# A change to a kernel

A Trainium2 kernel in Tile. Each change is traced through the code before it is run; then its result is given, and at the end why.

## The inputs

From the reference program:

~~~python
D_MODEL = 1024
BATCH = 1
SEQ = 512
DEPTH = 1
MEM_LEN = 256
EPS = 1e-6
MLA_HEADS = 8
MLA_NOPE = 64
MLA_ROPE = 32
MLA_V = 64
MLA_Q_RANK = 384
MLA_KV_RANK = 256
ROPE_THETA = 10000.0
Q_BLOCK = 128
ML_HEADS = 8
ML_DK = 64
ML_DV = 64
ML_CHUNK = 64
CONV_WIDTH = 5
MEM_HEADS = 4
MEM_HEAD_DIM = 128
MLA_WIDTH = MLA_HEADS * MLA_V
ML_WIDTH = ML_HEADS * ML_DV
MEM_WIDTH = MEM_HEADS * MEM_HEAD_DIM
N_BRANCH = 3
BRANCH_WIDTH = 512
N_ML_GATES = 4 * ML_HEADS
N_IN = N_BRANCH * D_MODEL + MLA_Q_RANK + MLA_KV_RANK + MLA_ROPE + 3 * ML_WIDTH + N_ML_GATES + MEM_WIDTH
D_FF = -(-8 * D_MODEL // (3 * 256)) * 256
kernel_name = "hybrid_mla_mlstm_memory_gated_block"
~~~

The reference program's inputs, by name, type and shape:

~~~text
x: float32 [1, 512, 1024]
mem: float32 [1, 256, 1024]
positions: int32 [1, 512]
g_mix: float32 [1, 1024]
w_in: float32 [1, 1024, 5824]
mla_g_q: float32 [1, 384]
mla_g_kv: float32 [1, 256]
mla_w_uq: float32 [1, 384, 8, 96]
mla_w_uk: float32 [1, 256, 8, 64]
mla_w_uv: float32 [1, 256, 8, 64]
ml_conv_w: float32 [1, 5, 512]
ml_w_q: float32 [1, 8, 64, 64]
ml_w_k: float32 [1, 8, 64, 64]
ml_gate_bias: float32 [1, 4, 8]
ml_g_head: float32 [1, 512]
mem_g: float32 [1, 1024]
mem_w_kv: float32 [1, 1024, 1024]
w_branch: float32 [1, 3, 512, 1024]
w_out: float32 [1, 1024, 1024]
g_ffn: float32 [1, 1024]
w_ffn_gate: float32 [1, 1024, 2816]
w_ffn_up: float32 [1, 1024, 2816]
w_ffn_down: float32 [1, 2816, 1024]
g_final: float32 [1024]
~~~

## The kernel

This version passes the check below.

~~~python
from contextlib import ExitStack
from itertools import chain
import numpy as np
import concourse.bass as bass
import concourse.tile as tile
from concourse import mybir
from concourse.masks import make_identity
from concourse._compat import with_exitstack
F32 = mybir.dt.float32
F32R = mybir.dt.float32r
I32 = mybir.dt.int32
AF = mybir.ActivationFunctionType
ALU = mybir.AluOpType
AX = mybir.AxisListType
PSUM = bass.MemoryType.PSUM
P = 128
S = 512
NT = S // P
D = 1024
KD = D // P
DFF = 2816
NF = DFF // P
MEM = 256
NMT = MEM // P
QR = 384
KVR = 256
EPS = 1e-6
MLA_SCALE = 96 ** -0.5
MEM_SCALE = 128 ** -0.5
NEG = -1.0e30
MAGIC = 12582912.0
TWO_PI = 2.0 * np.pi
def _parts(value, bits, count):
    out = []
    rest = np.longdouble(value)
    for _ in range(count):
        m, e = np.frexp(float(rest))
        q = np.floor(m * 2.0 ** bits) / 2.0 ** bits * 2.0 ** int(e)
        out.append(float(q))
        rest = rest - np.longdouble(q)
    return out
_LPI = np.longdouble("6.283185307179586476925286766559005768")
BIG_PARTS = _parts(_LPI * 4096, 7, 7)
PI_PARTS = _parts(_LPI, 12, 3)
@with_exitstack
def block_kernel(ctx, tc, x, mem, pos, inv, g_mix, mem_g, g_ffn, g_final, g_q, g_kv, gate_bias,
                 g_head, conv_w, w_zt, w_kt, w_vm, w_uq, w_uk, w_uv, w_qk,
                 w_br, w_out, w_fg, w_fu, w_fd, out):
    nc = tc.nc
    mm = nc.tensor.matmul
    V = nc.vector
    A = nc.scalar
    const = ctx.enter_context(tc.tile_pool(name="const", bufs=1))
    stage = ctx.enter_context(tc.tile_pool(name="stage", bufs=1))
    ident = const.tile([P, P], F32, name="ident")
    make_identity(nc, ident)
    mhalf = const.tile([P, 32], F32, name="mhalf")
    nc.gpsimd.memset(mhalf, -0.5)
    ones = const.tile([P, P], F32, name="ones")
    nc.gpsimd.memset(ones, 1.0)
    def bcast_rows(t, src):
        nc.gpsimd.dma_start(out=t, in_=src.partition_broadcast(P))
    def split(hi, lo, src, scale=None):
        if scale is None:
            A.activation(hi, src, AF.Copy)
            V.tensor_tensor(out=lo, in0=src, in1=hi, op=ALU.subtract)
        else:
            A.activation(hi, src, AF.Copy, scale=scale)
            V.scalar_tensor_tensor(out=lo, in0=src, scalar=scale, in1=hi, op0=ALU.mult, op1=ALU.subtract)
    def wload(src, n=1024, raw=None, into=None):
        if raw is None:
            raw = stage.tile([P, 1024], F32, name="raw", tag="raw", bufs=2)[:, :n]
            nc.sync.dma_start(out=raw, in_=src)
        hi, lo = into or [stage.tile([P, 1024], F32R, name=nm, tag=nm, bufs=3)[:, :n] for nm in ("w_hi", "w_lo")]
        split(hi, lo, raw)
        return hi, lo
    def mm3(ps, terms, start=True, stop=True):
        n = len(terms)
        for i, (wh, wl, ah, al) in enumerate(terms):
            mm(ps, wh, ah, start=start and i == 0, stop=False)
            mm(ps, wh, al, start=False, stop=False)
            mm(ps, wl, ah, start=False, stop=stop and i == n - 1)
    def bank(pool):
        return pool.tile([P, 512], F32, name=pool.name, tag=pool.name)
    def rsqrt_mean(pool, ss, n, count, tag):
        v = pool.tile([P, n], F32, name=f"{tag}_v", tag=f"{tag}_v", bufs=2)
        V.tensor_scalar(out=v, in0=ss, scalar1=1.0 / count, scalar2=EPS, op0=ALU.mult, op1=ALU.add)
        r = pool.tile([P, n], F32, name=f"{tag}_r", tag=f"{tag}_r", bufs=2)
        nc.gpsimd.tensor_tensor(out=r, in0=v, in1=mhalf[:, :n], op=ALU.pow)
        return r
    def transpose_split(pp, src, nk, hi, lo, t):
        for k0 in range(0, nk, 4):
            n = min(4, nk - k0)
            tp = pp.tile([P, 512], F32, name=pp.name, tag=pp.name)
            for k in range(n):
                nc.tensor.transpose(tp[:, k * P:(k + 1) * P], src[:, (k0 + k) * P:(k0 + k + 1) * P], ident)
            tv = tp[:, :n * P].rearrange("p (k c) -> p k c", k=n)
            split(hi[:, k0:k0 + n, t * P:(t + 1) * P], lo[:, k0:k0 + n, t * P:(t + 1) * P], tv)
    with ExitStack() as mix:
        base = tc.alloc_tile_pool(name="base", bufs=1, side="right")
        pg = tc.alloc_tile_pool(name="pg", bufs=2, space=PSUM)
        psc = tc.alloc_tile_pool(name="psc", bufs=2, space=PSUM)
        ptp = tc.alloc_tile_pool(name="ptp", bufs=2, space=PSUM)
        ppv = tc.alloc_tile_pool(name="ppv", bufs=2, space=PSUM)
        h_hi = base.tile([P, KD, S], F32R, name="h_hi")
        h_lo = base.tile([P, KD, S], F32R, name="h_lo")
        kraw = base.tile([64, S], F32, name="kraw")
        cs = base.tile([P, NT, 64], F32, name="cs")
        ccol = base.tile([P, NT, 2, 32], F32, name="ccol")
        em = base.tile([P, NT, 2, 32], F32, name="em")
        convw = base.tile([P, 4, 5], F32, name="convw")
        gh2 = base.tile([P, 4], F32, name="gh2")
        bias_t = base.tile([P, 1], F32, name="bias_t")
        gq_t = base.tile([P, 3], F32, name="gq_t")
        gkv_t = base.tile([P, 2], F32, name="gkv_t")
        dpool = ctx.enter_context(tc.tile_pool(name="dpool", bufs=1, space=bass.MemoryType.DRAM))
        a_dr = dpool.tile([8, NT, 640], F32, name="a_dr")
        def gemm_t(ps, wh, wl, nk, ah, al, w0=0):
            mm3(ps, [(wh[:, w0 + k * P:w0 + (k + 1) * P], wl[:, w0 + k * P:w0 + (k + 1) * P],
                      ah[:, k], al[:, k]) for k in range(nk)])
        Z_MISC, Z_ML, Z_CKV, Z_CQ, Z_GATE = 4, 5, 17, 19, 22
        def z_tile(idx):
            wh, wl = wload(w_zt[idx])
            ps = bank(pg)
            gemm_t(ps, wh, wl, KD, h_hi, h_lo)
            return ps
        def alloc_o(pool, name):
            return (pool.tile([P, 4, S], F32R, name=f"{name}_hi", tag="o_hi"),
                    pool.tile([P, 4, S], F32R, name=f"{name}_lo", tag="o_lo"))
        def gate(order, m, th):
            A.activation(th, z_tile(Z_GATE + order * 8 + m), AF.Tanh, scale=0.5)
            return th
        def gates(order, held):
            tiles = [o1.tile([P, 4, S], F32, name=f"th_{tag}", tag=tag) for tag in ("o_hi", "o_lo")]
            for m in range(KD):
                held[m] = gate(order, m, tiles[m // 4][:, m % 4])
                yield
        def merge_branch(order, b, o_hi, o_lo, ths):
            def gate_step(m):
                if m < KD and m not in ths:
                    ths[m] = gate(order, m, gpool.tile([P, S], F32, name="th", tag="th", bufs=3))
                    yield
            yield from gate_step(0)
            for m in range(KD):
                yield from gate_step(m + 1)
                if m % 2 == 0:
                    wb = wload(w_br[b, m // 2])
                th = ths.pop(m)
                pj = bank(pg)
                gemm_t(pj, wb[0], wb[1], 4, o_hi, o_lo, w0=(m % 2) * 512)
                if order == 0:
                    V.scalar_tensor_tensor(out=merged[:, m], in0=th, scalar=1.0, in1=pj, op0=ALU.add, op1=ALU.mult)
                else:
                    V.scalar_tensor_tensor(out=th, in0=th, scalar=1.0, in1=pj, op0=ALU.add, op1=ALU.mult)
                    nc.gpsimd.tensor_tensor(out=merged[:, m], in0=merged[:, m], in1=th, op=ALU.add)
                if order == 2:
                    split(mg_hi[:, m], mg_lo[:, m], merged[:, m], scale=0.5)
                yield
        o0 = tc.alloc_tile_pool(name="o0", bufs=1, side="right")
        mp = tc.alloc_tile_pool(name="memp", bufs=1, side="right")
        k_hi = mp.tile([P, 4, MEM], F32R, name="k_hi")
        k_lo = mp.tile([P, 4, MEM], F32R, name="k_lo")
        v_hi = mp.tile([P, NMT, 512], F32R, name="v_hi")
        v_lo = mp.tile([P, NMT, 512], F32R, name="v_lo")
        lf = tc.alloc_tile_pool(name="mlf", bufs=1)
        vhs, kls = [], []
        for i in range(2):
            vh = lf.tile([P, NT, 2, 66], F32R, name=f"vh{i}")
            vhs.append(vh)
            kls.append([lf.tile([P, S], F32R, name=f"klo{i}{u}") for u in range(2)])
        up = lf.tile([P, S + 4], F32, name="up")
        def prepare():
            for dst, src in ((bias_t, gate_bias), (convw, conv_w), (gh2, g_head), (gq_t, g_q), (gkv_t, g_kv)):
                nc.sync.dma_start(out=dst, in_=src)
            V.tensor_scalar(out=gh2, in0=gh2, scalar1=0.5, scalar2=None, op0=ALU.mult)
            nc.gpsimd.memset(up, 0.0)
            for i in range(2):
                nc.gpsimd.memset(vhs[i].rearrange("p t h c -> p (t h) c")[:, :, 64:66].bitcast(F32), 1.0)
                nc.gpsimd.memset(kls[i][0][64:128].bitcast(F32), 0.0)
                nc.gpsimd.memset(kls[i][1][0:64].bitcast(F32), 0.0)
        fronts = {}
        def front(pr):
            klo, vh = kls[pr % 2], vhs[pr % 2]
            ps = z_tile(Z_ML + 3 * pr)
            A.activation(up[:, 2:2 + S], ps, AF.Copy)
            acc = lf.tile([P, S], F32, name="acc", tag="acc", bufs=1)
            V.tensor_scalar(out=acc, in0=up[:, 0:S], scalar1=convw[:, pr, 0:1], scalar2=None, op0=ALU.mult)
            for j in range(1, 5):
                V.scalar_tensor_tensor(out=acc, in0=up[:, j:j + S], scalar=convw[:, pr, j:j + 1], in1=acc,
                                       op0=ALU.mult, op1=ALU.add)
            yield
            ps = z_tile(Z_ML + 3 * pr + 1)
            vt = lf.tile([P, S], F32, name="vt", tag="vt", bufs=1)
            A.activation(vt, ps, AF.Copy)
            tp = bank(ptp)
            for t in range(NT):
                nc.tensor.transpose(tp[:, t * P:(t + 1) * P], vt[:, t * P:(t + 1) * P], ident)
            vl = lf.tile([P, NT, 2, 64], F32R, name="vl", tag="vl", bufs=2)
            split(vh[:, :, :, 0:64], vl, tp.rearrange("p (t h c) -> p t h c", t=NT, h=2))
            th = lf.tile([P, S], F32, name="cth", tag="cth", bufs=1)
            A.activation(th, acc, AF.Tanh, scale=0.5)
            V.scalar_tensor_tensor(out=acc, in0=th, scalar=1.0, in1=acc, op0=ALU.add, op1=ALU.mult)
            c_hi = lf.tile([P, S], F32R, name="c_hi", tag="c_hi", bufs=1)
            c_lo = lf.tile([P, S], F32R, name="c_lo", tag="c_lo", bufs=1)
            split(c_hi, c_lo, acc, scale=0.5)
            wh, wl = wload(w_qk[pr], n=256)
            psq = bank(psc)
            mm3(psq, [(wh[:, 0:P], wl[:, 0:P], c_hi, c_lo)])
            psk = bank(psc)
            mm3(psk, [(wh[:, P:2 * P], wl[:, P:2 * P], c_hi, c_lo)])
            qs_, kh_ = [], []
            for u in range(2):
                own = slice(u * 64, (u + 1) * 64)
                oth = slice((1 - u) * 64, (2 - u) * 64)
                q2 = lf.tile([P, S], F32R, name="q2", tag=f"q2{u}", bufs=2)
                k2 = lf.tile([P, S], F32R, name="k2", tag=f"k2{u}", bufs=2)
                A.activation(q2[own], psq[own], AF.Copy)
                V.tensor_tensor(out=q2[oth], in0=psq[own], in1=q2[own], op=ALU.subtract)
                A.activation(k2[own], psk[own], AF.Copy, scale=0.125)
                A.activation(k2[oth], psk[own], AF.Copy, scale=0.125)
                V.scalar_tensor_tensor(out=klo[u][own], in0=psk[own], scalar=0.125, in1=k2[own],
                                       op0=ALU.mult, op1=ALU.subtract)
                qs_.append(q2)
                kh_.append(k2)
            yield
            ps = z_tile(Z_ML + 3 * pr + 2)
            tho = lf.tile([P, S], F32, name="tho", tag="tho", bufs=2)
            A.activation(tho, ps, AF.Tanh, scale=0.5)
            fronts[pr] = (qs_, kh_, klo, vh, vl, tho)
            yield
        with tc.tile_pool(name="xp", bufs=1) as xp:
            mt_hi = xp.tile([P, KD, MEM], F32R, name="mt_hi")
            mt_lo = xp.tile([P, KD, MEM], F32R, name="mt_lo")
            gx_t = xp.tile([P, KD], F32, name="gx_t")
            mg_t = xp.tile([P, KD], F32, name="mg_t")
            def load_x(src, t, eng):
                xt = xp.tile([P, D], F32, name="xt", tag="xt", bufs=6)
                eng.dma_start(out=xt, in_=src[t * P:(t + 1) * P, :])
                return xt
            nc.scalar.dma_start(out=mg_t, in_=mem_g)
            nc.scalar.dma_start(out=gx_t, in_=g_mix)
            mxs = [load_x(mem, t, nc.sync) for t in range(NMT)]
            wvs = [wload(w_vm[c]) for c in range(2)]
            raws, xs = {}, []
            for c in range(2, 4):
                raws[c] = xp.tile([P, 1024], F32, name=f"vraw{c}")
                nc.sync.dma_start(out=raws[c], in_=w_vm[c])
                xs.append(load_x(x, c - 2, nc.sync))
            xs += [load_x(x, t, nc.sync) for t in range(2, NT)]
            for k0 in range(0, KD, 2):
                tp = bank(ptp if k0 % 4 else pg)
                for k in range(2):
                    for t in range(NMT):
                        c0 = k * MEM + t * P
                        nc.tensor.transpose(tp[:, c0:c0 + P], mxs[t][:, (k0 + k) * P:(k0 + k + 1) * P], ident)
                for k in range(2):
                    split(mt_hi[:, k0 + k], mt_lo[:, k0 + k], tp[:, k * MEM:(k + 1) * MEM], scale=mg_t[:, k0 + k:k0 + k + 1])
            rm = xp.tile([P, NMT], F32, name="rm")
            for t in range(NMT):
                junk = xp.tile([P, D], F32, name="junk", tag="junk", bufs=1)
                ss = xp.tile([P, 1], F32, name="ss", tag="ss", bufs=2)
                A.activation(junk, mxs[t], AF.Square, accum_out=ss)
                V.tensor_copy(rm[:, t:t + 1], rsqrt_mean(xp, ss, 1, D, "n"))
            for t in range(NT):
                junk = xp.tile([P, D], F32, name="junk", tag="junk", bufs=1)
                ss = xp.tile([P, 1], F32, name="ss", tag="ss", bufs=2)
                A.activation(junk, xs[t], AF.Square, accum_out=ss)
                r = rsqrt_mean(xp, ss, 1, D, "n")
                if t % 2:
                    A.activation(xs[t], xs[t], AF.Copy, scale=r)
                else:
                    V.tensor_scalar(out=xs[t], in0=xs[t], scalar1=r, scalar2=None, op0=ALU.mult)
            vps = [bank(psc) for _ in range(NMT)]
            for c in range(4):
                wh, wl = wvs[c] if c < 2 else wload(w_vm[c], raw=raws[c])
                for t in range(NMT):
                    ts = slice(t * P, (t + 1) * P)
                    mm3(vps[t], [(mt_hi[:, 2 * c + k, ts], mt_lo[:, 2 * c + k, ts],
                                  wh[:, k * 512:(k + 1) * 512], wl[:, k * 512:(k + 1) * 512]) for k in range(2)],
                        start=c == 0, stop=c == 3)
            rbc = xp.tile([P, MEM], F32, name="rbc")
            tp = bank(pg)
            for t in range(NMT):
                rb = xp.tile([P, P], F32, name="rb", tag="rb", bufs=2)
                V.tensor_scalar(out=rb, in0=ones, scalar1=rm[:, t:t + 1], scalar2=None, op0=ALU.mult)
                nc.tensor.transpose(tp[:, t * P:(t + 1) * P], rb, ident)
            A.activation(rbc, tp[:, :MEM], AF.Copy)
            for t in range(NMT):
                split(v_hi[:, t], v_lo[:, t], vps[t], scale=rm[:, t:t + 1])
            for h in range(4):
                for k in (2 * h, 2 * h + 1):
                    tp = bank(ptp)
                    for t in range(NT):
                        nc.tensor.transpose(tp[:, t * P:(t + 1) * P], xs[t][:, k * P:(k + 1) * P], ident)
                    split(h_hi[:, k], h_lo[:, k], tp, scale=gx_t[:, k:k + 1])
                wh, wl = wload(w_kt[h])
                ps = bank(pg)
                gemm_t(ps[:, :MEM], wh, wl, KD, mt_hi, mt_lo)
                kf = xp.tile([P, MEM], F32, name="kf", tag="kf", bufs=2)
                V.tensor_tensor(out=kf, in0=ps[:, :MEM], in1=rbc, op=ALU.mult)
                split(k_hi[:, h], k_lo[:, h], kf)
            prepare()
        def gate_chain():
            fp = mq
            G, F = slice(64, 96), slice(96, 128)
            t1 = fp.tile([P, S], F32, name="t1")
            t2 = fp.tile([P, S], F32, name="t2")
            t3 = fp.tile([P, S], F32, name="t3")
            gi = fp.tile([P, S], F32, name="gi")
            ps = z_tile(Z_MISC)
            A.activation(kraw, ps[0:64], AF.Copy)
            V.tensor_scalar(out=gi[64:128], in0=ps[64:128], scalar1=bias_t[64:128], scalar2=None, op0=ALU.add)
            yield
            V.scalar_tensor_tensor(out=t1[F], in0=gi[F], scalar=-1.0, in1=gi[F], op0=ALU.mult, op1=ALU.max)
            A.activation(t1[F], t1[F], AF.Exp, scale=-1.0)
            V.tensor_scalar(out=t2[F], in0=t1[F], scalar1=1.0, scalar2=None, op0=ALU.add)
            A.activation(t3[F], t2[F], AF.Ln)
            V.scalar_tensor_tensor(out=t2[F], in0=t2[F], scalar=-1.0, in1=t1[F], op0=ALU.add, op1=ALU.subtract)
            V.tensor_tensor(out=t3[F], in0=t3[F], in1=t2[F], op=ALU.subtract)
            lg, zero = t1, t2
            V.scalar_tensor_tensor(out=lg[G], in0=gi[F], scalar=0.0, in1=t3[F], op0=ALU.min, op1=ALU.subtract)
            nc.gpsimd.memset(zero[G], 0.0)
            yield
            for d in range(2):
                rev = slice(None, None, -1 if d else 1)
                mrow = fp.tile([P, S], F32, name="mrow", tag="mrow", bufs=1)
                V.tensor_tensor_scan(out=mrow[G, rev], data0=lg[G, rev], data1=gi[G, rev],
                                     initial=NEG, op0=ALU.add, op1=ALU.max)
                crow = fp.tile([P, S], F32, name="crow", tag="crow", bufs=1)
                hs = slice(64 + 8 * d, 72 + 8 * d)
                for j in range(NT):
                    js = slice(j * P, (j + 1) * P)
                    r0, r1 = (0, (j + 1) * P) if d else (j * P, S)
                    nf = S - j * P
                    c0, c1 = (nf, 640) if d else (0, nf)
                    brel = fp.tile([P, S], F32, name="brel", tag="brel", bufs=2)
                    bv = brel[:, r0:r1]
                    V.tensor_tensor_scan(out=bv[G, rev], data0=lg[:, r0:r1][G, rev], data1=zero[G, 0:r1 - r0],
                                         initial=0.0, op0=ALU.add, op1=ALU.add)
                    V.tensor_tensor(out=crow[G, js], in0=gi[G, js], in1=brel[G, js], op=ALU.subtract)
                    V.tensor_tensor(out=bv[G], in0=bv[G], in1=mrow[G, r0:r1], op=ALU.subtract)
                    nc.gpsimd.dma_start(out=a_dr[:, j, c0:c1], in_=brel[hs, r0:r1])
                    if j % 2:
                        yield
                for src, dst in ((crow, ccol), (mrow, em)):
                    tp = bank(ptp)
                    for t in range(NT):
                        nc.tensor.transpose(tp[:, t * 32:(t + 1) * 32], src[G, t * P:(t + 1) * P], ident[G, G])
                    tv = tp[:, :NT * 32].rearrange("p (t r) -> p t r", t=NT)
                    if src is crow:
                        A.activation(dst[:, :, d], tv, AF.Copy)
                    else:
                        A.activation(dst[:, :, d], tv, AF.Exp, scale=-1.0)
                yield
        om_hi, om_lo = alloc_o(o0, "om")
        def rope_angles():
            pos_i = mq.tile([P, NT], I32, name="pos_i")
            nc.gpsimd.dma_start(out=pos_i, in_=pos)
            inv_b = mq.tile([P, 16], F32, name="inv_b")
            bcast_rows(inv_b, inv)
            pos_f = mq.tile([P, NT], F32, name="pos_f")
            V.tensor_copy(pos_f, pos_i)
            def small(name):
                return mq.tile([P, NT, 16], F32, name=name)
            ang = small("ang")
            V.tensor_tensor(out=ang, in0=pos_f.unsqueeze(2).to_broadcast([P, NT, 16]),
                            in1=inv_b.unsqueeze(1).to_broadcast([P, NT, 16]), op=ALU.mult)
            def nearest(dst, src, c):
                V.tensor_scalar(out=dst, in0=src, scalar1=c, scalar2=MAGIC, op0=ALU.mult, op1=ALU.add)
                V.tensor_scalar(out=dst, in0=dst, scalar1=-MAGIC, scalar2=None, op0=ALU.add)
            def take(dst, k, c, src):
                V.scalar_tensor_tensor(out=dst, in0=k, scalar=-c, in1=src, op0=ALU.mult, op1=ALU.add)
            kh, kl, r_, t_ = small("kh"), small("kl"), small("r_"), small("t_")
            nearest(kh, ang, float(1.0 / (4096 * TWO_PI)))
            take(r_, kh, BIG_PARTS[0], ang)
            take(r_, kh, BIG_PARTS[1], r_)
            take(r_, kh, BIG_PARTS[2], r_)
            take(t_, kh, BIG_PARTS[3], r_)
            take(t_, kh, BIG_PARTS[4], t_)
            nearest(kl, t_, float(1.0 / TWO_PI))
            take(r_, kl, PI_PARTS[0], r_)
            take(r_, kh, BIG_PARTS[3], r_)
            take(r_, kh, BIG_PARTS[4], r_)
            take(r_, kl, PI_PARTS[1], r_)
            take(r_, kh, BIG_PARTS[5], r_)
            take(r_, kh, BIG_PARTS[6], r_)
            take(r_, kl, PI_PARTS[2], r_)
            nearest(kl, r_, float(1.0 / TWO_PI))
            for c in PI_PARTS:
                take(r_, kl, c, r_)
            V.tensor_scalar(out=r_, in0=r_, scalar1=3.1415925, scalar2=-3.1415925, op0=ALU.min, op1=ALU.max)
            V.scalar_tensor_tensor(out=t_, in0=r_, scalar=-1.0, in1=r_, op0=ALU.mult, op1=ALU.max)
            half_pi = mq.tile([P, 1], F32, name="half_pi")
            nc.gpsimd.memset(half_pi, float(np.pi / 2))
            c2, s2 = cs[:, :, 0:32], cs[:, :, 32:64]
            for u in range(2):
                A.activation(c2[:, :, u * 16:(u + 1) * 16], t_, AF.Sin, bias=half_pi, scale=-1.0)
            A.activation(s2[:, :, 0:16], r_, AF.Sin, scale=-1.0)
            A.activation(s2[:, :, 16:32], r_, AF.Sin)
            yield
        def mem_units():
            pss = {0: z_tile(0)}
            for h in range(4):
                q_hi = mq.tile([P, S], F32R, name="q_hi", tag="q_hi", bufs=2)
                q_lo = mq.tile([P, S], F32R, name="q_lo", tag="q_lo", bufs=2)
                split(q_hi, q_lo, pss[h], scale=MEM_SCALE)
                if h < 3:
                    pss[h + 1] = z_tile(h + 1)
                pt_hi = mq.tile([P, NMT, S], F32R, name="pt_hi", tag="pt_hi", bufs=1)
                pt_lo = mq.tile([P, NMT, S], F32R, name="pt_lo", tag="pt_lo", bufs=1)
                for half in range(2):
                    pn = []
                    for q in range(2):
                        qs = slice((2 * half + q) * P, (2 * half + q + 1) * P)
                        sc = bank(psc)
                        mm3(sc[:, :MEM], [(q_hi[:, qs], q_lo[:, qs], k_hi[:, h], k_lo[:, h])])
                        pn.append(softmax_rows(nc, mq, sc[:, :MEM], MEM, 4))
                    tp = bank(ptp)
                    for mt in range(NMT):
                        for q in range(2):
                            nc.tensor.transpose(tp[:, mt * 256 + q * P:mt * 256 + (q + 1) * P],
                                                pn[q][:, mt * P:(mt + 1) * P], ident)
                    hs = slice(half * 256, (half + 1) * 256)
                    split(pt_hi[:, :, hs], pt_lo[:, :, hs], tp.rearrange("p (m c) -> p m c", m=NMT))
                    if half == 0:
                        yield
                pv = bank(ppv)
                mm3(pv, [(v_hi[:, mt, h * P:(h + 1) * P], v_lo[:, mt, h * P:(h + 1) * P], pt_hi[:, mt], pt_lo[:, mt])
                         for mt in range(NMT)])
                split(om_hi[:, h], om_lo[:, h], pv)
                yield
        def head(pr, u, hn):
            qs_, kh_, klo, vh, vl, _ = fronts[pr]
            h = 2 * pr + u
            pvs = [bank(ppv) for _ in range(2)]
            st = {}
            def make(j):
                e = lp.tile([P, 640], F32, name="e", tag="e", bufs=3)
                nc.sync.dma_start(out=e, in_=a_dr[h, j].partition_broadcast(P))
                sc = bank(psc)
                js = slice(j * P, (j + 1) * P)
                mm(sc, kh_[u][:, js], qs_[u], start=True, stop=False)
                mm(sc, klo[u][:, js], qs_[u], start=False, stop=True)
                nf = S - j * P
                for d, c0, n, t0 in ((0, 0, nf, j * P), (1, nf, (j + 1) * P, 0)):
                    row = d * 8 + h
                    A.activation(e[:, c0:c0 + n], e[:, c0:c0 + n], AF.Exp, bias=ccol[:, j, d, row:row + 1])
                    dg = e[:, 0:P] if d == 0 else e[:, 640 - P:640]
                    sgn = 1 if d == 0 else -1
                    nc.gpsimd.affine_select(out=dg, in_=dg, pattern=[[sgn, P]], compare_op=ALU.is_ge,
                                            fill=0.0, base=0, channel_multiplier=-sgn)
                    V.tensor_tensor(out=e[:, c0:c0 + n], in0=e[:, c0:c0 + n], in1=sc[:, t0:t0 + n], op=ALU.mult)
                s_hi = lp.tile([P, 640], F32R, name="s_hi", tag="s_hi", bufs=2)
                s_lo = lp.tile([P, 640], F32R, name="s_lo", tag="s_lo", bufs=2)
                split(s_hi, s_lo, e)
                st[j] = (s_hi, s_lo, nf)
            def use(j, d, first, last):
                s_hi, s_lo, nf = st[j]
                c0, n, t0 = (0, nf, j * P) if d == 0 else (nf, (j + 1) * P, 0)
                pv = pvs[d]
                mm(pv[0:66, t0:t0 + n], vh[:, j, u], s_hi[:, c0:c0 + n], start=first, stop=False)
                mm(pv[0:64, t0:t0 + n], vl[:, j, u], s_hi[:, c0:c0 + n], start=False, stop=False)
                mm(pv[0:66, t0:t0 + n], vh[:, j, u], s_lo[:, c0:c0 + n], start=False, stop=last)
            make(0)
            make(3)
            use(0, 0, True, False)
            use(3, 1, True, False)
            use(0, 1, False, False)
            use(3, 0, False, False)
            make(1)
            make(2)
            use(1, 0, False, False)
            use(1, 1, False, False)
            use(2, 0, False, True)
            use(2, 1, False, True)
            yield
            hh = []
            for d in range(2):
                nt_ = lp.tile([66, S], F32, name="nt_", tag="nt_", bufs=2)
                A.activation(nt_, pvs[d][0:66], AF.Copy)
                tp = bank(ptp)
                for t in range(NT):
                    nc.tensor.transpose(tp[:, t * 66:(t + 1) * 66], nt_[:, t * P:(t + 1) * P], ident[0:66, 0:66])
                tv = tp[:, :NT * 66].rearrange("p (t c) -> p t c", t=NT)
                dn = lp.tile([P, NT], F32, name="dn", tag="dn", bufs=2)
                V.tensor_copy(dn, tv[:, :, 64])
                V.scalar_tensor_tensor(out=dn, in0=dn, scalar=-1.0, in1=dn, op0=ALU.mult, op1=ALU.max)
                V.tensor_tensor(out=dn, in0=dn, in1=em[:, :, d, d * 8 + h], op=ALU.max)
                V.reciprocal(dn, dn)
                ht = lp.tile([P, NT, 64], F32, name="ht", tag="ht", bufs=2)
                V.tensor_tensor(out=ht, in0=tv[:, :, 0:64], in1=dn.unsqueeze(2).to_broadcast([P, NT, 64]), op=ALU.mult)
                hh.append(ht)
            V.tensor_tensor(out=hn[:, :, u], in0=hh[0], in1=hh[1], op=ALU.add)
            yield
        def finish_pair(pr, hn, o_hi, o_lo):
            tho = fronts[pr][5]
            sq = lp.tile([P, NT * 2, 64], F32, name="sq", tag="sq", bufs=1)
            hv = hn.rearrange("p t u c -> p (t u) c")
            A.activation(sq, hv, AF.Square)
            ss = lp.tile([P, 8], F32, name="ss8", tag="ss8", bufs=2)
            V.tensor_reduce(out=ss, in_=sq, axis=AX.X, op=ALU.add)
            r = rsqrt_mean(lp, ss, 8, 64, "h")
            V.tensor_tensor(out=hv, in0=hv, in1=r.unsqueeze(2).to_broadcast([P, 8, 64]), op=ALU.mult)
            tp = bank(ptp)
            for t in range(NT):
                nc.tensor.transpose(tp[:, t * P:(t + 1) * P], hn[:, t].rearrange("p u c -> p (u c)"), ident)
            V.scalar_tensor_tensor(out=tho, in0=tho, scalar=1.0, in1=tp, op0=ALU.add, op1=ALU.mult)
            split(o_hi[:, pr], o_lo[:, pr], tho, scale=gh2[:, pr:pr + 1])
        def ml_units(o_hi, o_lo):
            for pr in range(4):
                nxt = front(pr + 2) if pr < 2 else iter(())
                hn = lp.tile([P, NT, 2, 64], F32, name="hn", tag="hn", bufs=2)
                for u in range(2):
                    for _ in head(pr, u, hn):
                        yield
                finish_pair(pr, hn, o_hi, o_lo)
                for _ in nxt:
                    yield
        def run(main, fill, ratio, acc=0.0):
            for _ in main:
                acc += ratio
                while acc >= 1.0:
                    acc -= 1.0
                    next(fill, None)
        mq = tc.alloc_tile_pool(name="mema", bufs=1)
        early = chain(gate_chain(), front(0), rope_angles(), front(1))
        run(mem_units(), early, 1.75)
        for _ in early:
            pass
        mq.release()
        mp.release()
        o1 = tc.alloc_tile_pool(name="o1", bufs=1, side="right")
        gpool = tc.alloc_tile_pool(name="gpool", bufs=1, side="right")
        merged = gpool.tile([P, KD, S], F32, name="merged")
        lp = tc.alloc_tile_pool(name="ml", bufs=1)
        ob_hi, ob_lo = alloc_o(o1, "ob")
        held = {}
        fill = chain(merge_branch(0, 2, om_hi, om_lo, {}), merge_branch(1, 1, ob_hi, ob_lo, {}), gates(2, held))
        run(ml_units(ob_hi, ob_lo), fill, 0.5)
        for _ in range(7):
            next(fill, None)
        lp.release()
        lf.release()
        cqkv = tc.alloc_tile_pool(name="cqkv", bufs=1)
        cq_hi = cqkv.tile([P, 3, S], F32R, name="cq_hi")
        cq_lo = cqkv.tile([P, 3, S], F32R, name="cq_lo")
        ck_hi = cqkv.tile([P, 2, S], F32R, name="ck_hi")
        ck_lo = cqkv.tile([P, 2, S], F32R, name="ck_lo")
        kk = [[cqkv.tile([P, S], F32R, name=f"kk{u}{w}") for w in range(2)] for u in range(2)]
        tabs = [cqkv.tile([P, S], F32, name=f"tab{i}") for i in range(2)]
        def latent_units():
          with tc.tile_pool(name="rope", bufs=1) as rp:
            def sums(sq, i, sqs):
                if i:
                    V.tensor_tensor(out=sqs, in0=sqs, in1=sq, op=ALU.add)
            def factor(sqs, count, tag):
                tp = bank(ptp)
                for t in range(NT):
                    mm(tp[:, 2 * t:2 * t + 2], sqs[:, t * P:(t + 1) * P], ones[:, 0:2], start=True, stop=True)
                ss = rp.tile([P, NT], F32, name=f"ss{tag}")
                V.tensor_copy(ss, tp[:, :2 * NT].rearrange("p (t c) -> p t c", c=2)[:, :, 0])
                return rsqrt_mean(rp, ss, NT, count, tag)
            raws, sqs = [], None
            for i in range(2):
                ps = z_tile(Z_CKV + i)
                sq = rp.tile([P, S], F32, name="sq", tag="sq", bufs=2)
                A.activation(sq, ps, AF.Square)
                sqs = sqs or sq
                sums(sq, i, sqs)
                raw = rp.tile([P, S], F32, name=f"craw{i}")
                V.tensor_scalar(out=raw, in0=ps, scalar1=gkv_t[:, i:i + 1], scalar2=None, op0=ALU.mult)
                raws.append(raw)
                yield
            rk = factor(sqs, KVR, "k")
            rbc = bank(ptp)
            for t in range(NT):
                rb = rp.tile([P, P], F32, name="rb", tag="rb", bufs=2)
                V.tensor_scalar(out=rb, in0=ones, scalar1=rk[:, t:t + 1], scalar2=None, op0=ALU.mult)
                nc.tensor.transpose(rbc[:, t * P:(t + 1) * P], rb, ident)
            for i in range(2):
                V.tensor_tensor(out=raws[i], in0=raws[i], in1=rbc, op=ALU.mult)
                split(ck_hi[:, i], ck_lo[:, i], raws[i])
            sqs = None
            for i in range(3):
                ps = z_tile(Z_CQ + i)
                sq = rp.tile([P, S], F32, name="sq", tag="sq", bufs=2)
                A.activation(sq, ps, AF.Square)
                sqs = sqs or sq
                sums(sq, i, sqs)
                split(cq_hi[:, i], cq_lo[:, i], ps, scale=gq_t[:, i:i + 1])
                if i == 0:
                    sel = rp.tile([64, 4, 32], F32, name="sel")
                    V.tensor_tensor(out=sel[:, 0], in0=ident[0:64, 0:32], in1=ident[0:64, 32:64], op=ALU.add)
                    V.tensor_copy(sel[:, 1:4], sel[:, 0:1].to_broadcast([64, 3, 32]))
                    tp = bank(ptp)
                    for t in range(NT):
                        nc.tensor.transpose(tp[0:64, t * P:(t + 1) * P], cs[:, t], ident)
                    V.tensor_tensor(out=kraw, in0=kraw, in1=tp[0:64], op=ALU.mult)
                    kro = bank(psc)
                    mm(kro, sel.rearrange("p a b -> p (a b)"), kraw, start=True, stop=True)
                    for u in range(2):
                        rs = slice((1 - u) * 64, (2 - u) * 64)
                        split(kk[u][0][rs], kk[u][1][rs], kro[rs])
                yield
            rq = factor(sqs, QR, "q")
            for i in range(2):
                tb = rp.tile([P, NT, P], F32, name=f"tb{i}")
                nc.gpsimd.memset(tb, MLA_SCALE)
                o = 64 if i == 0 else 0
                V.tensor_scalar(out=tb[:, :, o:o + 64], in0=cs, scalar1=MLA_SCALE, scalar2=None, op0=ALU.mult)
                tp = bank(ptp)
                for t in range(NT):
                    V.tensor_scalar(out=tb[:, t], in0=tb[:, t], scalar1=rq[:, t:t + 1], scalar2=None, op0=ALU.mult)
                    nc.tensor.transpose(tp[:, t * P:(t + 1) * P], tb[:, t], ident)
                A.activation(tabs[i], tp, AF.Copy)
            yield
        def mla_units(o_hi, o_lo):
            with tc.tile_pool(name="mla", bufs=1) as ap:
                vv = None
                for pr in range(4):
                    wk = wload(w_uk[pr], n=256)
                    kp = bank(psc)
                    gemm_t(kp, wk[0], wk[1], 2, ck_hi, ck_lo)
                    for u in range(2):
                        rs = slice(u * 64, (u + 1) * 64)
                        split(kk[u][0][rs], kk[u][1][rs], kp[rs])
                    if pr % 2 == 0:
                        wv = wload(w_uv[pr // 2], n=512)
                        vv = ap.tile([P, NT, 4, P], F32R, name="vv", tag="vv", bufs=1)
                        for t in range(NT):
                            ts = slice(t * P, (t + 1) * P)
                            ps = bank(psc)
                            mm3(ps[:, :256], [(ck_hi[:, k, ts], ck_lo[:, k, ts], wv[0][:, k * 256:(k + 1) * 256],
                                               wv[1][:, k * 256:(k + 1) * 256]) for k in range(2)])
                            pvw = ps[:, :256].rearrange("p (h c) -> p h c", h=4)
                            split(vv[:, t, :, 0:64], vv[:, t, :, 64:128], pvw)
                    yield
                    for u in range(2):
                        h = 2 * pr + u
                        wq = wload(w_uq[h], n=384)
                        ps = bank(psc)
                        gemm_t(ps, wq[0], wq[1], 3, cq_hi, cq_lo)
                        qa = ap.tile([P, S], F32, name="pn", tag="pn", bufs=3)
                        V.tensor_tensor(out=qa, in0=ps, in1=tabs[u], op=ALU.mult)
                        q_hi = ap.tile([P, S], F32R, name="qh", tag="qh", bufs=2)
                        q_lo = ap.tile([P, S], F32R, name="ql", tag="ql", bufs=2)
                        split(q_hi, q_lo, qa)
                        for half in range(2):
                            pn = []
                            for q in range(2):
                                qs = slice((2 * half + q) * P, (2 * half + q + 1) * P)
                                sc = bank(psc)
                                mm3(sc, [(q_hi[:, qs], q_lo[:, qs], kk[u][0], kk[u][1])])
                                pn.append(softmax_rows(nc, ap, sc, S, 3))
                            pt_hi = ap.tile([P, NT, 256], F32R, name="pth", tag="pth", bufs=2)
                            pt_lo = ap.tile([P, NT, 256], F32R, name="ptl", tag="ptl", bufs=2)
                            for kt in range(0, NT, 2):
                                tp = bank(ptp)
                                for c in range(2):
                                    for q in range(2):
                                        nc.tensor.transpose(tp[:, c * 256 + q * P:c * 256 + (q + 1) * P],
                                                            pn[q][:, (kt + c) * P:(kt + c + 1) * P], ident)
                                split(pt_hi[:, kt:kt + 2], pt_lo[:, kt:kt + 2], tp.rearrange("p (c q) -> p c q", c=2))
                            pv = bank(ppv)
                            for kt in range(NT):
                                vs = vv[:, kt, (pr % 2) * 2 + u]
                                mm(pv[:, :256], vs, pt_hi[:, kt], start=kt == 0, stop=False)
                                mm(pv[:, :256], vs, pt_lo[:, kt], start=False, stop=kt == NT - 1)
                            ov = ap.tile([P, 256], F32, name="ov", tag="ov", bufs=2)
                            rs = slice(u * 64, (u + 1) * 64)
                            hs = slice(half * 256, (half + 1) * 256)
                            A.activation(ov[rs], pv[64:128, :256], AF.Copy)
                            V.tensor_tensor(out=ov[rs], in0=pv[0:64, :256], in1=ov[rs], op=ALU.add)
                            split(o_hi[rs, pr, hs], o_lo[rs, pr, hs], ov[rs])
                            yield
        run(latent_units(), fill, 0.0)
        for _ in range(2):
            next(fill, None)
        oa_hi, oa_lo = alloc_o(o0, "oa")
        run(mla_units(oa_hi, oa_lo), fill, 1.1)
        for _ in fill:
            pass
        cqkv.release()
        for pool in (ppv, ptp, psc):
            pool.release()
        po = tc.alloc_tile_pool(name="po", bufs=4, space=PSUM)
        pt = tc.alloc_tile_pool(name="pt", bufs=2, space=PSUM)
        mpool = mix.enter_context(tc.tile_pool(name="mpool", bufs=1))
        mg_hi = mpool.tile([P, KD, S], F32R, name="mg_hi")
        mg_lo = mpool.tile([P, KD, S], F32R, name="mg_lo")
        wo_t = [[mpool.tile([P, 1024], F32R, name=f"wo{c}{i}") for i in range(2)] for c in range(4)]
        for _ in merge_branch(2, 0, oa_hi, oa_lo, held):
            pass
        for pool in (gpool, o1, o0, base):
            pool.release()
        keep = ctx.enter_context(tc.tile_pool(name="keep", bufs=1, side="right"))
        hp = tc.alloc_tile_pool(name="hp", bufs=1, side="right")
        gff_b = hp.tile([P, D], F32, name="gff_b")
        bcast_rows(gff_b, g_ffn)
        gfin_b = keep.tile([P, D], F32, name="gfin_b")
        bcast_rows(gfin_b, g_final)
        x2 = [keep.tile([P, D], F32, name=f"x2_{t}") for t in range(NT)]
        for t in range(NT):
            nc.gpsimd.dma_start(out=x2[t], in_=x[t * P:(t + 1) * P, :])
        h2_hi = hp.tile([P, KD, S], F32R, name="h2_hi")
        h2_lo = hp.tile([P, KD, S], F32R, name="h2_lo")
        H = D // 2
        def out_mm(ps, c0, n, w, k0, t, ah, al, start, stop):
            ts = slice(t * P, (t + 1) * P)
            mm3(ps[:, :n], [(ah[:, k0 + k, ts], al[:, k0 + k, ts], w[0][:, k * H + c0:k * H + c0 + n],
                             w[1][:, k * H + c0:k * H + c0 + n]) for k in range(2)], start=start, stop=stop)
        def add_part(ps, t, c0, n, ss):
            xs = x2[t][:, c0:c0 + n]
            V.tensor_tensor(out=xs, in0=ps, in1=xs, op=ALU.add)
            junk = keep.tile([P, H], F32, name="junk", tag="junk", bufs=2)[:, :n]
            A.activation(junk, xs, AF.Square, accum_out=ss)
        def rms(ssum, base_v):
            v = keep.tile([P, 1], F32, name="f_v", tag="f_v", bufs=2)
            V.tensor_scalar(out=v, in0=ssum, scalar1=1.0 / D, scalar2=base_v, op0=ALU.mult, op1=ALU.add)
            r = keep.tile([P, 1], F32, name="f_r", tag="f_r", bufs=2)
            nc.gpsimd.tensor_tensor(out=r, in0=v, in1=mhalf[:, :1], op=ALU.pow)
            return r
        def partial(ssum, base_v):
            v = keep.tile([P, 1], F32, name="f_p", tag="f_p", bufs=2 * NT)
            V.tensor_scalar(out=v, in0=ssum, scalar1=1.0 / D, scalar2=base_v, op0=ALU.mult, op1=ALU.add)
            return v
        def projection(banks, w, nch, tail, ah, al, hold, early, done):
            vs = []
            for half in range(2):
                parts = [[(bank(p), 0, H)] for p in banks[half]] + [None] * half
                if half:
                    parts[-1] = [(bank(p), c0, H // 2) for p, c0 in zip(banks[2], (0, H // 2))]
                lead = nch if half == 0 else nch - tail
                for c in range(lead):
                    wc = wload(w[half, c])
                    for t in range(NT):
                        for part in parts[t]:
                            out_mm(*part, wc, 2 * c, t, ah, al, c == 0, c == nch - 1)
                if half == 0:
                    for t in range(NT):
                        ss = keep.tile([P, 1], F32, name="ssx", tag="ssx", bufs=2 * NT)
                        add_part(parts[t][0][0], t, 0, H, ss)
                        vs.append(partial(ss, EPS))
                        early(t)
                else:
                    wcs = hold(lead)
                    for t in range(NT):
                        for part in parts[t]:
                            for i, c in enumerate(range(lead, nch)):
                                out_mm(*part, wcs[i], 2 * c, t, ah, al, c == 0, c == nch - 1)
                            ps, c0, n = part
                            ss = keep.tile([P, 1], F32, name="ssx", tag="ssx", bufs=2 * NT)
                            add_part(ps[:, :n], t, H + c0, n, ss)
                            if c0 + n < H:
                                vs[t] = partial(ss, vs[t])
                        done(t, rms(ss, vs[t]))
        def hold_out(lead):
            return [wload(w_out[1, c], into=wo_t[c]) for c in range(lead, 4)]
        def to_h2(t, r):
            xn = hp.tile([P, D], F32, name="xn", tag="xn", bufs=2)
            for u in range(2):
                us = slice(u * H, (u + 1) * H)
                V.scalar_tensor_tensor(out=xn[:, us], in0=x2[t][:, us], scalar=r, in1=gff_b[:, us], op0=ALU.mult, op1=ALU.mult)
            transpose_split(pt, xn, KD, h2_hi, h2_lo, t)
        projection(((po,) * 4, (po,) * 3, (po, pg)), w_out, 4, 4, mg_hi, mg_lo, hold_out, lambda t: None, to_h2)
    fin = ctx.enter_context(tc.tile_pool(name="fin", bufs=1))
    act_hi = fin.tile([P, NF, S], F32R, name="act_hi")
    act_lo = fin.tile([P, NF, S], F32R, name="act_lo")
    for f in range(NF):
        pss = []
        ws = [wload(w[f]) for w in (w_fg, w_fu)]
        pss = [bank(pg), bank(po)]
        nsp = 2 if f < 2 else 1
        for q in range(nsp):
            cs = slice(q * S // nsp, (q + 1) * S // nsp)
            for ps, (wh, wl) in zip(pss, ws):
                mm3(ps[:, cs], [(wh[:, k * P:(k + 1) * P], wl[:, k * P:(k + 1) * P], h2_hi[:, k, cs], h2_lo[:, k, cs])
                                for k in range(KD)])
        th = fin.tile([P, S], F32, name="th", tag="th", bufs=2)
        A.activation(th, pss[0], AF.Tanh, scale=0.5)
        V.scalar_tensor_tensor(out=th, in0=th, scalar=1.0, in1=pss[0], op0=ALU.add, op1=ALU.mult)
        V.tensor_tensor(out=th, in0=th, in1=pss[1], op=ALU.mult)
        split(act_hi[:, f], act_lo[:, f], th, scale=0.5)
    hp.release()
    last = tc.alloc_tile_pool(name="last", bufs=1, side="right")
    wd_t = [[last.tile([P, 1024], F32R, name=f"wd{c}{i}") for i in range(2)] for c in range(3)]
    xg = [last.tile([P, D], F32, name=f"xg{t}") for t in range(NT)]
    def hold_down(lead):
        return [wload(w_fd[1, c], into=wd_t[c - lead]) for c in range(lead, NF // 2)]
    def gain_low(t):
        nc.gpsimd.tensor_tensor(out=xg[t][:, :H], in0=x2[t][:, :H], in1=gfin_b[:, :H], op=ALU.mult)
    def store(t, r):
        rows = slice(t * P, (t + 1) * P)
        A.activation(xg[t][:, :H], xg[t][:, :H], AF.Copy, scale=r)
        nc.scalar.dma_start(out=out[rows, :H], in_=xg[t][:, :H])
        V.scalar_tensor_tensor(out=xg[t][:, H:], in0=x2[t][:, H:], scalar=r, in1=gfin_b[:, H:], op0=ALU.mult, op1=ALU.mult)
        nc.sync.dma_start(out=out[rows, H:], in_=xg[t][:, H:])
    projection(((po,) * 4, (pg, pg, pt), (pt, po)),
               w_fd, NF // 2, 3, act_hi, act_lo, hold_down, gain_low, store)
    for pool in (last, pt, po, pg):
        pool.release()
def softmax_rows(nc, pool, sc, n, bufs):
    nm = pool.tile([P, 1], F32, name="nm", tag="nm", bufs=4)
    nc.vector.tensor_reduce(out=nm, in_=sc, axis=AX.X, op=ALU.max, negate=True)
    pn = pool.tile([P, n], F32, name="pn", tag="pn", bufs=bufs)
    sm = pool.tile([P, 1], F32, name="sm", tag="sm", bufs=4)
    nc.scalar.activation(pn, sc, AF.Exp, bias=nm, accum_out=sm)
    rs = pool.tile([P, 1], F32, name="rs", tag="rs", bufs=4)
    nc.vector.reciprocal(rs, sm)
    nc.scalar.activation(pn, pn, AF.Copy, scale=rs)
    return pn
def kernel(**inputs):
    import concourse.bacc as bacc
    from concourse.bass_utils import run_bass_kernel_spmd
    g = {k: np.asarray(v) for k, v in inputs.items()}
    f = np.float32
    def tiles(w, n):
        k, c = w.shape
        return w.reshape(k // P, P, c // n, n).transpose(2, 1, 0, 3).reshape(c // n, P, (k // P) * n)
    def rows(w, n):
        k, c = w.shape
        return w.reshape(k // (n * P), n, P, c).transpose(0, 2, 1, 3).reshape(k // (n * P), P, n * c)
    w_in = g["w_in"][0]
    cuts = np.cumsum([0, 3 * D, QR, KVR, 32, 512, 512, 512, 32, 512])
    z_gate, z_cq, z_ckv, z_kr, z_mu, z_mv, z_mo, z_mg, z_mq = (w_in[:, cuts[i]:cuts[i + 1]] for i in range(9))
    mg = z_mg.reshape(D, 2, 2, 8)
    pad = np.zeros((D, 16), f)
    misc = np.concatenate([z_kr, z_kr[:, 16:], z_kr[:, :16], mg[:, :, 0].reshape(D, 16), pad,
                           mg[:, :, 1].reshape(D, 16), pad], 1)
    gb = g["ml_gate_bias"][0].reshape(2, 2, 8)
    bias = np.concatenate([np.zeros(64, f), gb[:, 0].reshape(16), pad[0], gb[:, 1].reshape(16), pad[0]])
    ml = [tiles(w, P) for w in (z_mu, z_mv, z_mo)]
    w_zt = np.concatenate([tiles(z_mq, P), tiles(misc, P), np.stack(ml, 1).reshape(12, P, 1024), tiles(z_ckv, P), tiles(z_cq, P)]
                          + [tiles(z_gate[:, b * D:(b + 1) * D], P) for b in (2, 1, 0)])
    w_kv = g["mem_w_kv"][0]
    uq = g["mla_w_uq"][0]
    nope, rope = uq[:, :, :64], uq[:, :, 64:]
    swap = np.concatenate([rope[:, :, 16:], rope[:, :, :16]], 2)
    w_uq = np.concatenate([tiles(np.concatenate([a[:, h] for a in ((nope, rope, swap) if h % 2 == 0 else (rope, swap, nope))],
                                                1), P) for h in range(8)])
    uk = g["mla_w_uk"][0].reshape(2, P, 4, P)
    uv = g["mla_w_uv"][0].reshape(2, P, 2, 256)
    qk = np.zeros((4, P, 2, P), f)
    for i, nm in enumerate(("ml_w_q", "ml_w_k")):
        w = g[nm][0]
        for h in range(8):
            u = slice((h % 2) * 64, (h % 2) * 64 + 64)
            qk[h // 2, u, i, u] = w[h]
    w_br = np.stack([tiles(g["w_branch"][0, b], P).reshape(4, 2, P, 512).transpose(0, 2, 1, 3).reshape(4, P, 1024)
                     for b in range(3)])
    fd = g["w_ffn_down"][0]
    wo = g["w_out"][0]
    arrays = {
        "x": g["x"][0], "mem": g["mem"][0], "pos": g["positions"][0].reshape(NT, P).T,
        "inv": (f(10000.0) ** (-np.arange(16, dtype=f) / f(16))).astype(f),
        "g_mix": g["g_mix"][0].reshape(KD, P).T, "mem_g": g["mem_g"][0].reshape(KD, P).T, "g_ffn": g["g_ffn"][0], "g_final": g["g_final"],
        "g_q": g["mla_g_q"][0].reshape(3, P).T, "g_kv": g["mla_g_kv"][0].reshape(2, P).T, "gate_bias": bias.reshape(P, 1),
        "g_head": g["ml_g_head"][0].reshape(4, P).T,
        "conv_w": g["ml_conv_w"][0].reshape(5, 4, P).transpose(2, 1, 0),
        "w_zt": w_zt,
        "w_kt": tiles(w_kv[:, :512], P), "w_vm": rows(w_kv[:, 512:], 2),
        "w_uq": w_uq, "w_uk": uk.transpose(2, 1, 0, 3).reshape(4, P, 256), "w_uv": uv.transpose(2, 1, 0, 3).reshape(2, P, 512),
        "w_qk": qk.reshape(4, P, 256), "w_br": w_br,
        "w_out": np.stack([rows(wo[:, :512], 2), rows(wo[:, 512:], 2)]),
        "w_fg": tiles(g["w_ffn_gate"][0], P), "w_fu": tiles(g["w_ffn_up"][0], P),
        "w_fd": np.stack([rows(fd[:, :512], 2), rows(fd[:, 512:], 2)]),
    }
    arrays = {k: np.ascontiguousarray(v) for k, v in arrays.items()}
    nc = bacc.Bacc("TRN2", target_bir_lowering=False, num_devices=1)
    args = [nc.dram_tensor(f"{k}_d", a.shape, mybir.dt.from_np(a.dtype), kind="ExternalInput").ap() for k, a in arrays.items()]
    y = nc.dram_tensor("y_d", (S, D), F32, kind="ExternalOutput").ap()
    with tile.TileContext(nc, schedule_with_timeline_sim=True) as tc:
        block_kernel(tc, *args, y)
    r = run_bass_kernel_spmd(nc, [{f"{k}_d": a for k, a in arrays.items()}], core_ids=[0])
    return r.results[0]["y_d"].reshape(1, S, D)
~~~

## The check

Each version is built for the chip and then run in the instruction-level simulator with its race detector on. The run must end, and the outputs must be finite and agree with the reference within bounds. A version can fail by a data race, a semaphore race, a deadlock, NaN or inf, wrong values, a read of memory that it has not written, or a refusal by the build. The simulator fills memory that was never written with NaN and refuses most reads of bytes that still belong to an earlier tile. Tile gives a tile its slot at its first write; tiles of one tag take their slots in the order in which the code first writes them, while other ready work may be reordered; a deadlock over slots is found when the kernel is built.

## Change 1, to the kernel above

~~~diff
--- before.py
+++ after.py
@@ -100,8 +100,8 @@
         base = tc.alloc_tile_pool(name="base", bufs=1, side="right")
         pg = tc.alloc_tile_pool(name="pg", bufs=2, space=PSUM)
         psc = tc.alloc_tile_pool(name="psc", bufs=2, space=PSUM)
-        ptp = tc.alloc_tile_pool(name="ptp", bufs=2, space=PSUM)
-        ppv = tc.alloc_tile_pool(name="ppv", bufs=2, space=PSUM)
+        ptp = tc.alloc_tile_pool(name="ptp", bufs=3, space=PSUM)
+        ppv = tc.alloc_tile_pool(name="ppv", bufs=1, space=PSUM)
         h_hi = base.tile([P, KD, S], F32R, name="h_hi")
         h_lo = base.tile([P, KD, S], F32R, name="h_lo")
         kraw = base.tile([64, S], F32, name="kraw")
~~~

### Trace

1. The diff has one hunk with two lines. `ptp` goes from `bufs=2` to `bufs=3`, and `ppv` from `bufs=2` to `bufs=1`, both in PSUM. Each pool is used through `bank(pool)` with one tag, the pool name, and tiles `[P, 512]` F32, which is 2 KiB per partition or one bank. No shape, index or semaphore is edited.

2. Does the bank total fit? Before: pg 2 + psc 2 + ptp 2 + ppv 2 = 8. After: 2 + 2 + 3 + 1 = 8. The Trainium skill's PSUM page gives 8 banks of 2 KiB per partition, so it fits exactly. Later `for pool in (ppv, ptp, psc): pool.release()` frees 1 + 3 + 2 = 6, and `po` (4) plus `pt` (2) take 6. Release order is the reverse of allocation order. Space closes.

3. Users of `ptp`: memory and x transposes, `front`, `gate_chain`, `mem_units`, `head`, `finish_pair`, `factor`, `latent_units`. A third slot only relaxes a wait. In `latent_units`, `rbc = bank(ptp)` is held while no other ptp tile is taken in that loop; three slots contain it. This closes.

4. Users of `ppv`: `mem_units` has `pv = bank(ppv)`, `mla_units` has `pv = bank(ppv)`, and `head` has `pvs = [bank(ppv) for _ in range(2)]`. The first two hold one tile at a time. In `mem_units`, `mm3(pv, ...)` writes it and `split(om_hi[:, h], om_lo[:, h], pv)` reads it last; the next head's pv then waits for that split. Its work does not depend on the next pv. In `mla_units` the last readers are `A.activation(ov[rs], pv[64:128, :256], AF.Copy)` and the following `V.tensor_tensor`; the next half waits for them. Both run with one slot, more slowly.

5. `head` for pr=0, u=0 needs two live tiles. First writes in code order:
 - `use(0, 0, True, False)` writes `pvs[0][0:66, 0:512]`, giving pvs[0] the only slot.
 - `use(3, 1, True, False)` writes `pvs[1][0:66, 0:512]` (j=3, d=1, n=512), the first write of pvs[1]. It needs a ppv slot.

6. Can pvs[0] be released before that write? Its later accesses are `use(3, 0, False, False)`, `use(1, 0, ...)`, `use(2, 0, False, True)`, and the read `A.activation(nt_, pvs[d][0:66], AF.Copy)` for d=0. Release depends on all accessors. The question is whether the scheduler may run those d=0 matmuls and the copy ahead of the blocked `use(3, 1)`.

7. By data alone, the d=0 chain is: use(0,0), use(3,0), use(1,0), use(2,0), copy. Each needs `s_hi`, `s_lo` from `make(j)`. Those tiles have `bufs=2`. make(0) takes slot one, make(3) takes slot two. make(1) writes a third `s_hi`, which needs the tile of j=0 or that of j=3 released: j=0's after its accessors use(0,0) and use(0,1), j=3's after use(3,1) and use(3,0). make(2) then needs one more of these tiles released.

8. use(0,1) writes `pvs[1]` with `start=False`, at d=1, c0=512, n=128, t0=0. It accumulates on the region `use(3, 1, True, False)` started, so it follows use(3,1). Use(3,1) waits for the ppv slot. So the j=0 pair of `s_hi`/`s_lo` is not released while pvs[1] has no slot.

9. Closing the cycle:
 - pvs[1]'s first write waits for release of pvs[0].
 - Release of pvs[0] waits for use(1,0) and use(2,0).
 - use(1,0) waits for `split(s_hi, s_lo, e)` in make(1).
 - That split waits for release of j=0's or j=3's `s_hi`, whose accessors use(0,1) and use(3,1) both wait on pvs[1].
 Reordering other ready work cannot break it, since every edge is a data or slot dependence. Even with more `s_hi` slots, pulling d=0 forward would be needed; with two it is impossible.

10. Could an earlier failure occur? Before `head`, the ppv users are only `mem_units`, closed in step 4. Fill work (`merge_branch`, `gates`) uses pg, and `front(2)` uses pg, ptp and psc; none frees a ppv slot. The first `head` call is reached on every build, as `ml_units` runs pr=0, u=0 unconditionally.

11. Could it instead appear as a race or stale read? Two live tiles never share a slot: pvs[1] gets its slot only at its first write, after pvs[0] is released. No bank is aliased, so `start=True` of pvs[1] never clears pvs[0]'s written bits. Wrong values and a PSUM conflict are therefore not reached; the schedule stops first.

12. Finding: the bank count fits and `ptp` is safe, but `head` keeps two `ppv` accumulators interleaved on one slot, and the two-slot `s_hi`/`s_lo` tags tie them into a closed wait. This is certain on every schedule and is expected to be met when the kernel is built, as a deadlock over slots in the first `head`.

Verdict before the run: it deadlocks (chance of passing: 2 in 100).

### Result

The version deadlocked.

~~~text
DeadlockException: Deadlock detected!
Tile ppv_1425 (needed by I-1459, InstMatmult from kernel.py::461) is waiting for a slot of tag 'ppv' (without tag= or offset=, a tile's tag is its name) of pool 'ppv' (bufs=1); all of that tag's slots are held by ppv_1424.
Tile s_hi_1479 (needed by I-1481, InstActivation from kernel.py::65) is waiting for a slot of tag 's_hi' (without tag= or offset=, a tile's tag is its name) of pool 'ml' (bufs=2); all of that tag's slots are held by s_hi_1437, s_hi_1452.
Tile e_1589 (needed by I-1590, InstDMACopy from kernel.py::439) is waiting for a slot of tag 'e' (without tag= or offset=, a tile's tag is its name) of pool 'ml' (bufs=3); all of that tag's slots are held by e_1468, e_1483, e_1574.
Tile psc_1633 (needed by I-1634, InstMatmult from kernel.py::442) is waiting for a slot of tag 'psc' (without tag= or offset=, a tile's tag is its name) of pool 'psc' (bufs=2); all of that tag's slots are held by psc_1591, psc_1618.
Tile tho_1902 (needed by I-1903, InstActivation from kernel.py::228) is waiting for a slot of tag 'tho' (without tag= or offset=, a tile's tag is its name) of pool 'mlf' (bufs=2); all of that tag's slots are held by tho_1179, tho_1407.
Tile c_hi_2314 (needed by I-2316, InstActivation from kernel.py::68) is waiting for a slot of tag 'c_hi' (without tag= or offset=, a tile's tag is its name) of pool 'mlf' (bufs=1); all of that tag's slots are held by c_hi_1819.
Tile vt_2301 (needed by I-2302, InstActivation from kernel.py::194) is waiting for a slot of tag 'vt' (without tag= or offset=, a tile's tag is its name) of pool 'mlf' (bufs=1); all of that tag's slots are held by vt_1806.
Tile w_hi_2381 (needed by I-2383, InstActivation from kernel.py::65) is waiting for a slot of tag 'w_hi' (without tag= or offset=, a tile's tag is its name) of pool 'stage' (bufs=3); all of that tag's slots are held by w_hi_1825, w_hi_2320, w_hi_2348.
[cut]
~~~

## Trying a fix

Steps 5 to 9 found this: `ppv_1425` waits while `ppv_1424` holds the one `ppv` slot, and `s_hi_1479` waits on `s_hi_1437` and `s_hi_1452`. `ppv` at `bufs=1` set it off. `head` needs a second bank; the third `ptp` slot supplies it, keeping both changed counts.

~~~diff
--- before.py
+++ after.py
@@ -433,5 +433,5 @@
             qs_, kh_, klo, vh, vl, _ = fronts[pr]
             h = 2 * pr + u
-            pvs = [bank(ppv) for _ in range(2)]
+            pvs = [bank(ppv), bank(ptp)]
             st = {}
             def make(j):
~~~

Both accumulators now have a slot, so `use(3, 1, True, False)` can start and `use(0, 1, False, False)` can free the first `s_hi`. The bank total stays 8 and the tile shape is unchanged. The new risk is a cycle over `ptp`: `pvs[1]` stays live across the transposes for d=0, which makes two live `ptp` tiles against three slots. The next `head` takes its pair after those copies in code order, so a pass is expected. Chance of passing: 94 in 100.

The patched version passed the check.

The run confirms that `head` completes with one `ppv` and one `ptp` accumulator, and that `mem_units` and `mla_units` run with one `ppv` slot; the patched version was not run on a chip. The patch cures the fault and keeps both changed counts. It gives up the third `ptp` slot while `head` accumulates: `pvs[1]` holds one, which leaves two for transposes, as before the change.

## Why change 1 failed

Two rules decide it. The statement of the check says that a tile gets its slot at its first write; Tile frees that slot only after all accessors of the tile. Before the change, `ppv` with `bufs=2` gave `pvs[0]` and `pvs[1]` a slot each, so neither first write waited for the other's last access. After it, the first write of `pvs[1]` waits for the last access of `pvs[0]`, which needs the `s_hi` of `make(1)`; that tile needs one of the two `s_hi` slots, and these are held until `use(0, 1, False, False)` and `use(3, 1, True, False)`, which both write `pvs[1]`.

On a chip. The build stops while the instructions are being ordered, so no program exists and nothing reaches a chip.

The trace in hindsight. Steps 5 to 9 decide it.

Step 3 is false in its list, "Users of `ptp`: memory and x transposes, `front`, `gate_chain`, `mem_units`, `head`, `finish_pair`, `factor`, `latent_units`": `mla_units` also has `tp = bank(ptp)`. The conclusion about the extra slot is unaffected.

The recounts hold: 2 + 2 + 3 + 1 = 8 banks; 1 + 3 + 2 = 6 freed and 4 + 2 taken; `use(3, 1)` has n=512, and `use(0, 1)` has c0=512, n=128.

The patched version keeps one `ppv` slot throughout, so its pass supports step 4 for `mem_units` and `mla_units` alike.

To carry over. When a change lowers a pool's `bufs`, count the tiles of that tag that are live together, and follow the accessors that release the older one, through their data and through other slot-limited tags, to see whether they wait on the newer one's first write.
